# A change to a kernel

A Trainium2 kernel in raw Bass. Each change is traced through the code before it is run; then its result is given, and at the end why.

## The inputs

From the reference program:

~~~python
D_MODEL = 1024
BATCH = 1
SEQ = 1024
DEPTH = 1
A_GROUPS = 4
A_GROUP_CH = 128
A_CHUNK = 128
A_WIDTH = A_GROUPS * A_GROUP_CH
B_HEADS = 4
B_HEAD_DIM = 128
B_CONV = 4
B_CHUNK = 64
B_WIDTH = B_HEADS * B_HEAD_DIM
C_PATTERNS = ((128, 1), (512, 4), (2048, 16))
C_GROUPS = 3
C_HEADS = 4
C_HEAD_DIM = 128
C_BLOCK = 128
C_WIDTH = C_HEADS * C_HEAD_DIM
C_QK_W = C_GROUPS * C_WIDTH
REL_BUCKETS = 32
REL_MAX_DIST = 2048
N_BRANCH = 3
BRANCH_W = 512
N_IN = 2 * A_WIDTH + 4 * B_WIDTH + 2 * B_HEADS + 2 * C_QK_W + C_WIDTH + N_BRANCH * D_MODEL
MOE_GROUPS = 4
MOE_EXPERTS_PER_GROUP = 8
MOE_EXPERTS = MOE_GROUPS * MOE_EXPERTS_PER_GROUP
MOE_TOPK = 2
MOE_FF = 512
MOE_BLOCK = 128
EPS = 1e-6
kernel_name = 'hybrid_gated_parallel_mixers_hier_moe'
~~~

The reference program's inputs, by name, type and shape:

~~~text
x: float32 [1, 1024, 1024]
norm_mix_g: float32 [1, 1024]
w_in: float32 [1, 1024, 9736]
a_ln_g: float32 [1, 512]
a_ln_b: float32 [1, 512]
a_w_s: float32 [1, 4, 128, 128]
a_b_s: float32 [1, 4, 128]
b_conv_w: float32 [1, 4, 1536]
b_a_log: float32 [1, 4]
b_dt_bias: float32 [1, 4]
b_norm_g: float32 [1, 128]
rel_bias: float32 [32, 12]
w_branch: float32 [1, 3, 512, 1024]
w_out: float32 [1, 1024, 1024]
norm_ffn_g: float32 [1, 1024]
w_group: float32 [1, 1024, 4]
w_expert: float32 [1, 1024, 32]
w1: float32 [1, 32, 1024, 512]
w3: float32 [1, 32, 1024, 512]
w2: float32 [1, 32, 512, 1024]
final_norm_g: float32 [1024]
~~~

## The kernel

This version passes the check below. Parts that the changes do not touch are left out, as marked.

~~~python
import math
from contextlib import ExitStack
import numpy as np
import concourse.bass as bass
from concourse import mybir
F32 = mybir.dt.float32
F32R = mybir.dt.float32r
I32 = mybir.dt.int32
ALU = mybir.AluOpType
ACT = mybir.ActivationFunctionType
AX = mybir.AxisListType.X
P = 128
T = 1024
# ... lines 14 to 100 left out
def build(nc, x, w_in_t, w_first, g_mix, a_ws_t, a_bs, a_gb, sel, relb, conv_w, b_hv, b_ng, b_masks, w_br, w_o, g_ffn, w_r, iotas, tok_ids, w_e, g_fin, out):
    ctx = ExitStack()
    with ctx:
# ... lines 104 to 109 left out
        ident = const("ident", [P, P])
        ones = const("ones", [P, P])
# ... lines 112 to 163 left out
        ps = [psum[:, b * HALF:(b + 1) * HALF] for b in range(8)]
# ... lines 165 to 327 left out
        def bheads(ap2):
            return ap2.rearrange("p (a n) -> p a n", a=1).to_broadcast([P, NH, P])
# ... lines 330 to 473 left out
        ybs = nc.dram_tensor("expert_rows", [2 * T, D], F32).ap()
# ... lines 475 to 490 left out
        s_ys = sem("expert_rows_stored")
# ... lines 492 to 535 left out
        def _(sp):
# ... lines 537 to 667 left out
        def _(pool):
            pool.memset(ident[:], 0.0).then_inc(s_cst, 1)
            pool.wait_ge(s_cst, 1)
            pool.affine_select(out=ident[:], in_=ident[:], compare_op=ALU.not_equal, fill=1.0, base=0,
                               pattern=[[-1, P]], channel_multiplier=1).then_inc(s_cst, 1)
            pool.memset(ones[:], 1.0).then_inc(s_cst, 1)
            pool.wait_ge(s_cst, 3)
            pool.memset(a_one[:], 1.0).then_inc(s_amask, 1)
            pool.wait_ge(s_amask, 1)
            pool.wait_ge(s_aload, 16 * 5)
            pool.memset(c_relb[REL_BUCKETS:REL_BUCKETS + 1, :], 1.0).then_inc(s_amask, 1)
            pool.wait_ge(s_amask, 2)
            pool.affine_select(out=aw[:], in_=aw[:], compare_op=ALU.is_ge, fill=0.0, base=0,
                               pattern=[[0, NH], [1, P]], channel_multiplier=-1).then_inc(s_amask, 1)
            pool.wait_ge(s_fr, 5)
            pool.dma_start(frs, c_fr[:]).then_inc(s_frd, 16)
            for n in range(NCONV):
                pool.wait_ge(s_bsilu, n + 1)
                pool.dma_start(bc_d[n * HD:(n + 1) * HD, :], co[:, n % 2]).then_inc(s_cvst[n % 2], 16)
            pool.wait_ge(s_ay, 2 * NH)
            pool.dma_start(ys[0:NC, :].rearrange("(g p) t -> p g t", p=P), a_u[:]).then_inc(s_yast, 16)
            def keys(h):
                if h:
                    pool.wait_ge(s_lg, 8 * h)
                for g in range(3):
                    pool.dma_start(c_k[:, g], pt[row_k(g, h):row_k(g, h) + HD, :]).then_inc(s_ck, 16)
            def table(h):
                if h:
                    pool.wait_ge(s_lb, 8 * h)
                at = 0
                for g in range(3):
                    n = BAND_COLS[g]
                    pool.dma_start(c_tab[:, BAND_AT[g]:BAND_AT[g] + n],
                                   bass.AP(tensor=frs.tensor, offset=(4 * g + h) * BIAS_LEN + at,
                                           ap=[[1, P], [1, n]])).then_inc(s_ctab, 16)
                    at += n + P - 1
            def queries(j):
                h, qt = j // 8, j % 8
                if j >= 3:
                    pool.wait_ge(s_lg, j - 2)
                for g in range(3):
                    pool.dma_start(c_q[:, j % 3, g], pt[row_q(g, h):row_q(g, h) + HD, qt * P:(qt + 1) * P]).then_inc(s_cq[j % 3], 16)
            def head_stored(h):
                pool.wait_ge(s_yo, 2 * h + 2)
                pool.dma_start(ys[2 * NC + h * HD:2 * NC + (h + 1) * HD, :], c_yt[:]).then_inc(s_ycst, 16)
            pool.wait_ge(s_rwb, 1)
            pool.dma_start(rows_d.rearrange("(a r) n -> r a n", a=2), rowsb[:]).then_inc(s_rwd, 16)
            pool.wait_ge(s_frd, 16)
            pool.wait_ge(s_yast, 16)
            pool.wait_ge(s_bss, NQ)
            for u in range(2):
                pool.wait_ge(s_cvst[u], 16 * NCONV // 2)
            for h in range(NH):
                if h % 2 == 0:
                    for i in range(13 + 6 * h, 16 + 6 * h):
                        pool.wait_ge(s_st[i % RING], 16 * (i // RING + 1))
                keys(h)
                table(h)
                for qt in range(8):
                    queries(8 * h + qt)
                    if h and qt == 5:
                        head_stored(h - 1)
            head_stored(NH - 1)
            pool.wait_ge(s_ycst, 16 * NH)
            pool.wait_ge(s_rwd, 16)
            phase_done(pool, "pool")
            for h in front:
                pool.sem_clear(h)
            pool.sem_inc(s_clr, 1)
            pool.wait_ge(s_q2, NT)
            pool.memset(pz[:], 0.0)
            pool.memset(xb[:], 0.0).then_inc(s_rix, 1)
            pool.wait_ge(s_rix, 1)
            last_row = pool.to_reg(2 * T - 1)
            def gather(b, at):
                pool.indirect_dma_start(out=xb[:], out_offset=None, in_=h2s,
                                        in_offset=bass.IndirectOffsetOnAxis(ap=at, axis=0),
                                        bounds_check=last_row, oob_is_err=False).then_inc(s_xb, 16)
            def next_gather(b):
                pool.wait_ge(s_xb, b * 16)
                pool.wait_ge(s_tx, b * 2)
                pool.tensor_copy(bidx[:], ridx[:, bass.ds(b, 1)])
                pool.drain()
                gather(b, bidx[:])
            def store(b, first=False):
                if not first:
                    pool.wait_ge(s_ys, b * 16)
                pool.wait_ge(s_ye, b * 2 + 2)
                pool.tensor_copy(aidx[:], ridx[:, bass.ds(b, 1)])
                pool.drain()
                pool.indirect_dma_start(out=ybs, out_offset=bass.IndirectOffsetOnAxis(ap=aidx[:], axis=0), in_=yb[:],
                                        in_offset=None, bounds_check=last_row, oob_is_err=False).then_inc(s_ys, 16)
            pool.wait_ge(s_rd1, TABLE_READ)
            for u in range(2):
                pool.wait_ge(s_x2d[u], 16 * NT)
            gather(0, ridx[:, 0:1])
            next_gather(1)
            next_gather(2)
            next_gather(3)
            store(0, True)
            with pool.Fori(2, NX - 2) as b:
                next_gather(b + 2)
                store(b - 1)
            for b in range(NX - 3, NX):
                store(b)
            pool.wait_ge(s_rd1, OVER_READ)
            nb = pool.value_load(bexp[0:1, N_OVER:N_OVER + 1], min_val=NX, max_val=NX + N_OVER)
            with pool.Fori(NX, NX + N_OVER) as b:
                with pool.If(b < nb):
                    pool.wait_ge(s_ys, b * 16)
                    pool.tensor_copy(aidx[:], ridx[:, bass.ds(b, 1)])
                    pool.drain()
                    gather(b, aidx[:])
                    pool.wait_ge(s_ye, b * 2 + 2)
                    pool.tensor_tensor(pz[:], pz[:], pz[:], ALU.add)
                    pool.drain()
                    pool.indirect_dma_start(out=ybs, out_offset=bass.IndirectOffsetOnAxis(ap=aidx[:], axis=0), in_=yb[:],
                                            in_offset=None, bounds_check=last_row, oob_is_err=False).then_inc(s_ys, 16)
            pool.wait_ge(s_ys, 16 * NX)
            phase_done(pool, "pool")
        @block.scalar
        def _(act):
            junk = psum[:, 6 * HALF:8 * HALF]
            def x_squares(t):
                act.wait_ge(s_xin[t], 16)
                if t:
                    act.wait_ge(s_ss0, t)
                nc.scalar.activation(junk, xs[:, t], ACT.Square, accum_out=ss[:, t:t + 1]).then_inc(s_ss0, 1)
            def x_root(n):
                act.wait_ge(s_ms0, n + 1)
                nc.scalar.activation(rs[:, 4 * n:4 * n + 4], ss[:, 4 * n:4 * n + 4], ACT.Sqrt).then_inc(s_rt0, 1)
            def w_high(c):
                act.wait_ge(s_wraw, 16 * (c + 1))
                if c >= 2:
                    act.wait_ge(s_grp, groups_done(c - 2))
                nc.scalar.copy(chunk_cols(w_h[:, c % 2], c), chunk_cols(wraw, c)).then_inc(s_wh, 1)
            def h_high(t):
                for q in range(2):
                    n = 2 * t + q
                    act.wait_ge(s_xt, n + 1)
                    nc.scalar.copy(hT_h[:, 4 * q:4 * q + 4, t * P:(t + 1) * P], banks4(2 + n % 4)).then_inc(s_hh, 1)
            def evacuate(n):
                c, g = chunk_group(n)
                bank = ps[n % 2]
                two = bank.rearrange("p (a n) -> p a n", a=2)
                act.wait_ge(s_grp, n + 1)
                if c == 0:
                    nc.scalar.copy(cv[:, g, CW:2 * CW], bank[:, 0:CW])
                    nc.scalar.copy(ba[:, g], bank[:, CW:CWX]).then_inc(s_ev, 1)
                elif c < CH_VA:
                    nc.scalar.copy(cv[:, 2 * g:2 * g + 2, 0:CW], two).then_inc(s_ev, 1)
                elif c < CH_U:
                    for a in range(2):
                        t = 2 * g + a
                        ins = nc.scalar.activation(av[:, t, (c - CH_VA) * CW:(c - CH_VA + 1) * CW], two[:, a], ACT.Gelu_apprx_tanh,
                                                   accum_out=a_sum2[:, c - CH_VA, t:t + 1])
                    ins.then_inc(s_ev, 1)
                elif c < CH_B:
                    nc.scalar.activation(a_u[:, 2 * (c - CH_U) + g // 2, (g % 2) * HALF:(g % 2 + 1) * HALF], bank,
                                         ACT.Gelu_apprx_tanh).then_inc(s_ev, 1)
                else:
                    r = 2 * (c - CH_B) + g // 2
                    if g % 2 == 0 and r >= RING:
                        old = r - RING
                        if old < KEPT_BLOCKS:
                            act.wait_ge(s_bconv, old + 1)
                        else:
                            act.wait_ge(s_st[old % RING], 16 * ((old - KEPT_BLOCKS) // RING + 1))
                    o = stage[:, r % RING, (g % 2) * HALF:(g % 2 + 1) * HALF]
                    if CH_Z <= c < CH_QK:
                        nc.scalar.activation(o, bank, ACT.Silu).then_inc(s_ev, 1)
                    elif CH_QK <= c < CH_GATE and (c - CH_QK) % 6 < 3:
                        nc.scalar.copy(o.rearrange("p (a n) -> p a n", a=4), banks4(n % 2)[:, :, ::-1]).then_inc(s_ev, 1)
                    else:
                        nc.scalar.copy(o, bank).then_inc(s_ev, 1)
            def v_squares(t):
                act.wait_ge(s_amu, 1)
                if t:
                    act.wait_ge(s_asq, t)
                nc.scalar.activation(ps[6], av[:, t], ACT.Square, bias=a_sum[:, t:t + 1], accum_out=a_sq[:, t:t + 1]).then_inc(s_asq, 1)
            def conv_silu(n):
                act.wait_ge(s_bconv, n + 1)
                nc.scalar.activation(co[:, n % 2], co[:, n % 2], ACT.Silu).then_inc(s_bsilu, 1)
                if n < NQ:
                    act.wait_ge(s_bsilu, n + 1)
                    if n >= 2:
                        act.wait_ge(s_bss, n - 1)
                    nc.scalar.activation(b_sq[:, n % 2], co[:, n % 2], ACT.Square).then_inc(s_bsq, 1)
            def small_act(part):
                if part == 0:
                    act.wait_ge(s_bload, 64)
                    nc.scalar.activation(eb[:], ba[:, :, 0:NH], ACT.Exp, scale=-1.0).then_inc(s_bn, 1)
                    nc.scalar.activation(ea[:], b_hvt[:, 0], ACT.Exp).then_inc(s_bn, 1)
                    act.wait_ge(s_bm, 1)
                    nc.scalar.activation(xn[:], xn[:], ACT.Exp).then_inc(s_bn, 1)
                elif part == 1:
                    act.wait_ge(s_bm, 3)
                    nc.scalar.activation(xl[:], xu[:], ACT.Ln).then_inc(s_bn, 1)
                    nc.scalar.activation(qr[:], qs[:], ACT.Ln).then_inc(s_bn, 1)
                    act.wait_ge(s_bn, 5)
                    nc.scalar.activation(qr[:], qr[:], ACT.Exp, scale=-0.5).then_inc(s_bn, 1)
# ... lines 869 to 1086 left out
            def rows_out(b, first):
                if not first:
                    act.wait_ge(s_ys, b * 16)
# ... lines 1090 to 1144 left out
        def _(dve):
# ... lines 1146 to 1210 left out
            per_tok = lambda ap: ap.rearrange("p (a n) -> p a n", a=1).to_broadcast([P, NT, NH])
# ... lines 1212 to 1357 left out
            def first_inverse(t):
# ... lines 1359 to 1361 left out
                nv.tensor_tensor(Di[:, t % 4], Di[:, t % 4], bheads(ident[:]), ALU.add).then_inc(s_d1, 1)
# ... lines 1363 to 1559 left out
            def first_of(oh_ap, vals, mx, S, n):
                g = S.stop - S.start
                c, least = cand[:, S, 0:n], cm[:, S]
                r.link(nv.tensor_tensor(c, vals, mx.to_broadcast([P, g, n]), ALU.is_equal))
                r.link(nv.scalar_tensor_tensor(c, c, -1000.0, iot[:, 0:n].rearrange("p (a n) -> p a n", a=1).to_broadcast([P, g, n]),
                                               ALU.mult, ALU.add))
                r.link(nv.tensor_reduce(least, c, axis=AX, op=ALU.min))
                r.link(nv.tensor_tensor(oh_ap, c, least.to_broadcast([P, g, n]), ALU.is_equal))
# ... lines 1568 to 1571 left out
            def route(n):
# ... lines 1573 to 1575 left out
                of_group = goh[:, S].rearrange("p t (g a) -> p t g a", a=1).to_broadcast([P, g, 4, 8])
# ... lines 1577 to 1586 left out
                for a in range(2):
                    r.link(nv.tensor_tensor(r4(O[:, a, S]), of_group,
                                            oh[:, a, S].rearrange("p t (a e) -> p t a e", a=1).to_broadcast([P, g, 4, 8]), ALU.mult))
                r.link(nv.tensor_tensor(Osum[:, S], O[:, 0, S], O[:, 1, S], ALU.add))
                assert r.n == ONE_HOTS[n], r.n
                r.link(nv.tensor_tensor(ohb[:, :, S], O[:, :, S],
                                        tids[:, S].rearrange("p t (a n) -> p a t n", n=1).to_broadcast([P, 2, g, NX]), ALU.mult))
# ... lines 1594 to 1599 left out
            def placed(n):
# ... lines 1601 to 1605 left out
                r.link(nv.tensor_tensor(dtmp[:, :, 0:g], O[:, :, S], ranks.to_broadcast([P, 2, g, NX]), ALU.mult))
# ... lines 1607 to 1609 left out
                for_pairs = dsum[:, :, S].rearrange("p a (t n) -> p a t n", n=1).to_broadcast([P, 2, g, P])
                r.link(nv.tensor_tensor(o[:, 0:2 * g].rearrange("p (a t) n -> p a t n", a=2), for_pairs,
                                        iotp[:].rearrange("p (a t n) -> p a t n", a=1, t=1).to_broadcast([P, 2, g, P]), ALU.is_equal))
# ... lines 1613 to 1616 left out
            def overflow():
                r.link(nv.memset(opre[:], 0.0))
                r.link(nv.tensor_tensor(gd[:], lg[:, :, 0:4], gm[:].to_broadcast([P, NT, 4]), ALU.subtract))
# ... lines 1620 to 1632 left out
                r.link(nv.tensor_tensor(otmp[:], O[:], opadf[:].rearrange("p (a t n) -> p a t n", a=1, t=1).to_broadcast([P, 2, NT, NX]), ALU.mult))
# ... lines 1634 to 1641 left out
                pairs = lambda ap, n: ap.rearrange("p a (t n) -> p (a t) n", n=1).to_broadcast([P, 2 * NT, n])
                along = lambda ap, n: ap.rearrange("p (a n) -> p a n", a=1).to_broadcast([P, 2 * NT, n])
                r.link(nv.tensor_tensor(ohb_over[:], pairs(ofhi[:, 1], N_OVER), along(iotp[:, 0:N_OVER], N_OVER), ALU.is_equal))
                r.link(nv.tensor_tensor(ohb_over[:].rearrange("p (a t) n -> p a t n", a=2), ohb_over[:].rearrange("p (a t) n -> p a t n", a=2),
                                        tids[:].rearrange("p t (a n) -> p a t n", n=1).to_broadcast([P, 2, NT, N_OVER]), ALU.mult))
# ... lines 1647 to 1649 left out
                r.link(nv.tensor_tensor(bcmp[:], ends.rearrange("p (a n) -> p a n", a=1).to_broadcast([P, N_OVER, NX]),
                                        iot[:, 32:32 + N_OVER].rearrange("p (n a) -> p n a", a=1).to_broadcast([P, N_OVER, NX]), ALU.is_le))
# ... lines 1652 to 1757 left out
        def _(pe):
            mm = nc.tensor.matmul
            pe.wait_ge(s_cst, 3)
            def x_transposed(t):
                pe.wait_ge(s_xn, t + 1)
                for q in range(2):
# ... lines 1764 to 1766 left out
                    for j in range(4):
                        k = 4 * q + j
                        ins = nc.tensor.transpose(ps[2 + n % 4][:, j * P:(j + 1) * P], xs[:, t, k * P:(k + 1) * P], ident[:])
# ... lines 1770 to 1799 left out
            def bias_products():
# ... lines 1801 to 1803 left out
                for b in range(5):
                    w = min(HALF, BIAS_LEN - b * HALF)
                    mm(ps[2 + b][0:12, 0:w], c_relb[:], c_sel[:, b * HALF:b * HALF + w], start=True, stop=True).then_inc(s_frmm, 1)
            def gated_sums(n):
# ... lines 1808 to 1812 left out
                for a in range(4):
                    o = ps[2 + n % 4][:, a * P:(a + 1) * P]
                    mm(o, av[:, 4 * q + a, g * HD:(g + 1) * HD], aw[:, g], start=True, stop=False)
                    ins = mm(o, a_one[:], a_bias[:, g * HD:(g + 1) * HD], start=False, stop=True)
                ins.then_inc(s_asv, 1)
            def square_sums(n):
                pe.wait_ge(s_bsq, n + 1)
                for t in range(NT):
                    ins = mm(ps[7][:, t * NQ + n:t * NQ + n + 1], b_sq[:, n % 2, t * P:(t + 1) * P], ones[:, 0:1], start=True, stop=True)
                ins.then_inc(s_bss, 1)
            def gate_sums():
                pe.wait_ge(s_bm, 4)
                pe.wait_ge(s_asq, NT)
                for n, m in enumerate((U_INCL, ones)):
                    ins = mm(ps[6][:, n * NT * NH:(n + 1) * NT * NH].rearrange("p (t n) -> p t n", n=NH), m[:], b_g[:],
                             start=True, stop=True)
                ins.then_inc(s_bgc, 1)
            def row_scales():
                pe.wait_ge(s_bm, 6)
                n = NT // 2 * N_ROWS
                for a in range(2):
                    ins = nc.tensor.transpose(ps[6][0:n, a * P:(a + 1) * P],
                                              SMr[:, a * (NT // 2):(a + 1) * (NT // 2)].rearrange("p t n -> p (t n)"), ident[:])
                ins.then_inc(s_rwt, 1)
            def logits(j):
                h, qt = j // 8, j % 8
                n, off, w = widths(qt)
                if qt == 0:
                    pe.wait_ge(s_ck, 48 * (h + 1))
                pe.wait_ge(s_cq[j % 3], 48 * (j // 3 + 1))
                if j:
                    pe.wait_ge(s_lb, j)
                else:
                    pe.wait_ge(s_ay, 2 * NH)
                for g in range(3):
                    at, key, left = off[g], (qt + 1 - n[g]) * P, n[g] * P
                    while left:
                        m = min(left, HALF - at % HALF)
                        ins = mm(psum[:, 2 * HALF + at:2 * HALF + at + m], c_q[:, j % 3, g], c_k[:, g, key:key + m], start=True, stop=True)
                        at, key, left = at + m, key + m, left - m
                ins.then_inc(s_lg, 1)
            def probs_transposed(j, r):
                qt, w = j % 8, widths(j % 8)[2]
                done = rounds_done(j) - rounds(j) + r
                pe.wait_ge(s_pa, j + 1)
                if done:
                    pe.wait_ge(s_pt2, done)
                else:
                    pe.wait_ge(s_rwb, 1)
                for k in range(4 * r, min(4 * r + 4, qt + 1)):
                    ins = nc.tensor.transpose(ps[6][:, (k - 4 * r) * P:(k - 4 * r + 1) * P],
                                              c_lg[:, j % 2, w - (qt + 1 - k) * P:w - (qt - k) * P], ident[:])
                ins.then_inc(s_tp, 1)
            def values(j):
                h, qt = j // 8, j % 8
                pe.wait_ge(s_pt2, rounds_done(j))
                if j:
                    pe.wait_ge(s_yc, j)
                if h:
                    pe.wait_ge(s_yo, 2 * (h - 1) + min(qt, 2))
                for k in range(qt + 1):
                    ins = mm(ps[7][:, 0:HD], c_pt[:, j % 2, k * P:(k + 1) * P], cv[:, k, h * HD:(h + 1) * HD], start=k == 0, stop=k == qt)
                ins.then_inc(s_pv, 1)
            def turn_rows(h, r, j):
                pe.wait_ge(s_yc, j + 1)
                if h + r:
                    pe.wait_ge(s_yo, 2 * h + r)
                for a in range(4):
                    ins = nc.tensor.transpose(ps[7][:, a * P:(a + 1) * P], c_rows[:, h % 2, 4 * r + a], ident[:])
                ins.then_inc(s_yt, 1)
            x_transposed(0)
            x_transposed(1)
            for t in range(NT):
                first_chunk(t)
                if t + 2 < NT:
                    x_transposed(t + 2)
            for n in range(FIRST_GROUPS, N_SLOT):
                j, phase = (n - C_SLOT) // 2, (n - C_SLOT) % 2
                step = 0 <= j < 8 * NH
                half_group(n, 0)
                if phase == 0 and 0 <= j + 1 < 8 * NH:
                    logits(j + 1)
                if step and phase == 0:
                    probs_transposed(j, 0)
                if step and phase == 1:
                    values(j)
                half_group(n, 1)
                if step and phase == 0 and rounds(j) == 2:
                    probs_transposed(j, 1)
                if phase == 1 and j >= 8 and j % 8 < 2:
                    turn_rows(j // 8 - 1, j % 8, min(j, 8 * NH - 1))
                if n == BIAS_SLOT:
                    bias_products()
                if A_SV_SLOT <= n < A_SV_SLOT + 2 * NH:
                    gated_sums(n - A_SV_SLOT)
                k = n - first_slot(CH_B) - 5
                if k >= 0 and k % 2 == 0 and k // 2 < NQ:
                    square_sums(k // 2)
                if n == SMALL_SLOT + 5:
                    gate_sums()
                if n == SMALL_SLOT + 9:
                    row_scales()
            phase_done(pe, "pe")
            def key_products(t):
                b = 6 if t == 1 else 4
                pe.wait_ge(s_rsc, 2 * t + 1)
                if t >= 2:
                    pe.wait_ge(s_d1, t)
                for h in range(NH):
                    ins = mm(banks4(b)[:, h], kn[:, k_slot(t), h], qn[:, t % 2, h], start=True, stop=True)
                ins.then_inc(s_kk, 1)
                pe.wait_ge(s_rsc, 2 * t + 2)
                if t >= 2:
                    pe.wait_ge(s_kd, 2 * t)
                if t >= 6 and t % 2 == 0:
                    pe.wait_ge(s_n1, t - 4)
                for h in range(NH):
                    ins = mm(banks4(b + 1)[:, h], kn[:, k_slot(t), h], kbn[:, t % 2, h], start=True, stop=True)
                ins.then_inc(s_kk, 1)
            def kv_transposed(t):
                b = 6 if t == 1 else 4
                pe.wait_ge(s_al, 2 * t + 1)
                for h in range(NH):
                    ins = nc.tensor.transpose(banks4(b)[:, h], kn[:, k_slot(t), h], ident[:])
                ins.then_inc(s_kv, 1)
                pe.wait_ge(s_al, 2 * t + 2)
                for h in range(NH):
                    ins = nc.tensor.transpose(banks4(b + 1)[:, h], kqv[:, t % 2, 2 * NH + h], ident[:])
                ins.then_inc(s_kv, 1)
            def lower_transposed(t):
                b = 6 if t == 1 else 4
                pe.wait_ge(s_al, 2 * t + 2)
                pe.wait_ge(s_kd, 2 * t + 1)
                for h in range(NH):
                    ins = nc.tensor.transpose(banks4(b)[:, h], LT[:, t % 4, h], ident[:])
                ins.then_inc(s_lt, 1)
            def level_product(i, l, u):
                t = 2 * i + u
                if l == 1:
                    pe.wait_ge(s_d1, t + 1)
                    if i:
                        pe.wait_ge(s_d, 12 * (i - 1) + 11 + u)
                else:
                    pe.wait_ge(s_d, 12 * i + 2 * (l - 2) + u + 1)
                for h in range(NH):
                    ins = mm(banks4(u)[:, h], LT[:, t % 4, h], Di[:, t % 4, h], start=True, stop=True)
                ins.then_inc(s_pp, 1)
            def inverse_transposed(i, l, u):
                t = 2 * i + u
                for h in range(NH):
                    ins = nc.tensor.transpose(banks4(2 + u)[:, h], Di[:, t % 4, h], ident[:])
                ins.then_inc(s_tr, 1)
            def level_correction(i, l, u):
                t, n = 2 * i + u, 12 * i + 2 * (l - 1) + u + 1
                pe.wait_ge(s_p, n)
                pe.wait_ge(s_r, n)
                for h in range(NH):
                    r, p = Ri[:, t % 4, h], Pm[:, u, h]
                    ins = mm(banks4(u)[:, h], *((r, p) if l < LEVELS - 1 else (p, r)), start=True, stop=True)
                ins.then_inc(s_x, 1)
            def state_read(t):
                pe.wait_ge(s_su, t + 1)
                if t == 0:
                    pe.wait_ge(s_d1, 2)
                for h in range(NH):
                    ins = mm(banks4(6)[:, h], kn[:, k_slot(t), h], S[:, h], start=True, stop=True)
                ins.then_inc(s_ks, 1)
            def v_new(t):
                pe.wait_ge(s_t, t + 1)
                pe.wait_ge(s_d, 12 * (t // 2) + 11 + t % 2)
                if t == 0:
                    pe.wait_ge(s_kd, 4)
                else:
                    pe.wait_ge(s_oe, t)
                if t >= 2 and t % 2 == 0:
                    pe.wait_ge(s_n1, t - 1)
                for h in range(NH):
                    ins = mm(banks4(7)[:, h], Ri[:, t % 4, h], tv[:, t % 2, h], start=True, stop=True)
                ins.then_inc(s_v, 1)
            def o_product(t):
                pe.wait_ge(s_vn, t + 1)
                pe.wait_ge(s_qd, t + 1)
                for h in range(NH):
                    mm(banks4(7)[:, h], S[:, h], qdec[:, t % 6, h], start=True, stop=False)
                    ins = mm(banks4(7)[:, h], vn[:, t % 2, h], AT[:, t % 6, h], start=False, stop=True)
                ins.then_inc(s_o, 1)
            def state_product(t):
                for h in range(NH):
                    ins = mm(banks4(6)[:, h], kdec[:, t % 6, h], vn[:, t % 2, h], start=True, stop=True)
                ins.then_inc(s_sm, 1)
            def o_means(t):
# ... lines 2004 to 2013 left out
                mm(ps[b], ones[:], o_sq[:, t % 2].rearrange("p h n -> p (h n)"), start=True, stop=True).then_inc(s_on, 1)
# ... lines 2015 to 2068 left out
            o_product(NT - 1)
            branch_half(0)
            o_means(NT - 1)
            for n in range(1, 6 * NB):
                branch_half(n)
            def out_half(t, r):
                tile, cols = slice(t * P, (t + 1) * P), slice(r * HALF, (r + 1) * HALF)
                if t >= 2:
                    pe.wait_ge(s_x2, 2 * (t - 2) + r + 1)
                if r == 0 and t == 4:
                    pe.wait_ge(s_ml, 2 * KD)
                for k in range(KD):
                    if t == 0 and r == 0:
                        pe.wait_ge(s_wol, k + 1)
                        pe.wait_ge(s_ml, 2 * k + 1)
                    ins = mm3(ps[4 + 2 * (t % 2) + r], m_h[:, k, tile], m_l[:, k, tile], wo_h[:, k, cols], wo_l[:, k, cols],
                              k == 0, k == KD - 1)
                ins.then_inc(s_po, 1)
            def h2_transposed(t):
                pe.wait_ge(s_xn2, t + 1)
                if t == 0:
                    pe.wait_ge(s_mg, 6 * NB)
                for q in range(2):
                    if t:
                        pe.wait_ge(s_h2, 2 * (t - 1) + q + 1)
                    for j in range(4):
                        k = 4 * q + j
                        ins = nc.tensor.transpose(ps[q][:, j * P:(j + 1) * P], xn2[:, t % 2, k * P:(k + 1) * P], ident[:])
                    ins.then_inc(s_t2, 1)
            def router(t):
                if t == 0:
                    pe.wait_ge(s_rc, 16 * 6)
                pe.wait_ge(s_h2, 2 * t + 2)
                if t:
                    pe.wait_ge(s_rd1, LOGITS_READ[t - 1])
                for k in range(KD):
                    ins = mm(ps[2][:, t * 36:(t + 1) * 36], h2T[:, t % 2, k], wr[:, k], start=k == 0, stop=k == KD - 1)
                ins.then_inc(s_rm, 1)
            def ranks(n):
                t0, t1 = ROUTE_GROUPS[n]
                pe.wait_ge(s_rd1, ONE_HOTS[n])
                mm(ps[3][:, t0 * NX:t1 * NX], strict[:], Osum[:, t0:t1].rearrange("p t n -> p (t n)"), start=True, stop=False)
                if n:
                    mm(ps[3][:, t0 * NX:t1 * NX].rearrange("p (t n) -> p t n", n=NX), ones[:],
                       acc[:, n - 1:n].to_broadcast([P, t1 - t0, NX]), start=False, stop=False)
                for t in range(t0, t1 - 1):
                    ins = mm(ps[3][:, (t + 1) * NX:t1 * NX].rearrange("p (t n) -> p t n", n=NX), ones[:],
                             Osum[:, t:t + 1].to_broadcast([P, t1 - 1 - t, NX]), start=False, stop=t == t1 - 2)
                ins.then_inc(s_rk, 1)
            def row_table(n):
                t0, t1 = ROUTE_GROUPS[n]
                pe.wait_ge(s_rd1, PLACED[n])
                for a in range(2):
                    for t in range(t0, t1):
                        o = ohp_last if n == 2 else ohp
                        ins = mm(ps[2][:, 320 + n * NX:320 + (n + 1) * NX], o[:, a * (t1 - t0) + t - t0], ohb[:, a, t],
                                 start=a == 0 and t == t0, stop=a == 1 and t == t1 - 1)
                ins.then_inc(s_rta, 1)
            def counts():
                o = ps[3][:, NT * NX:(NT + 1) * NX]
                mm(o, ones[:], acc[:, 1], start=True, stop=False)
                mm(o, ones[:], Osum[:, NT - 2], start=False, stop=False)
                mm(o, ones[:], Osum[:, NT - 1], start=False, stop=True).then_inc(s_cnt, 1)
            def overflow_table():
                pe.wait_ge(s_rd1, OVER_PLACED)
                for n in range(2 * NT):
                    ins = mm(ps[7][:, 0:N_OVER], ohp_over[:, n], ohb_over[:, n], start=n == 0, stop=n == 2 * NT - 1)
                ins.then_inc(s_ovt, 1)
            for t in range(NT):
                out_half(t, 0)
                if t:
                    h2_transposed(t - 1)
                if t == 6:
                    row_table(0)
                out_half(t, 1)
                if t:
                    router(t - 1)
                if t == 4:
                    ranks(0)
            ranks(1)
            h2_transposed(NT - 1)
            row_table(1)
            router(NT - 1)
            ranks(2)
            row_table(2)
            counts()
            def up(b):
                pe.wait_ge(s_xl, b * 2 + 2)
                for c in range(4):
                    pe.wait_ge(s_el13, b * 4 + (c + 1))
                    if c % 2 == 0 and not (isinstance(b, int) and b == 0):
                        pe.wait_ge((s_si, s_hd)[c // 2], b)
                    for kk in range(4):
                        k, cols = 4 * (c % 2) + kk, slice(kk * FF, (kk + 1) * FF)
                        ins = mm3(ps[2 + c // 2], xT_h[:, k], xT_l[:, k], e_h[:, c, cols], e_l[:, c, cols], k == 0, k == KD - 1)
                    ins.then_inc(s_e13, 1)
            def rows_transposed(b, peeled):
                pe.wait_ge(s_xb, b * 16 + 16)
                for r in range(2):
                    if not peeled:
                        pe.wait_ge(s_xl, b * 2 + (r - 1))
                    for j in range(4):
                        k = 4 * r + j
                        ins = nc.tensor.transpose(ps[r][:, j * P:(j + 1) * P], xb[:, k * P:(k + 1) * P], ident[:])
                    ins.then_inc(s_tx, 1)
            def down(b, at=4):
                pe.wait_ge(s_hl2, b + 1)
                if not (isinstance(b, int) and b == 0):
                    pe.wait_ge(s_ye, b * 2)
                for c in range(4, 6):
                    pe.wait_ge(s_el2, b * 2 + (c - 3))
                    for kk in range(2):
                        k = 2 * (c - 4) + kk
                        for r in range(2):
                            cols = slice(kk * D + r * HALF, kk * D + (r + 1) * HALF)
                            ins = mm3(ps[4 + r], hT2_h[:, k], hT2_l[:, k], e_h[:, at + c - 4, cols], e_l[:, at + c - 4, cols], k == 0, k == 3)
                    ins.then_inc(s_e2, 1)
            def hidden_transposed(b):
                pe.wait_ge(s_hd, b + 1)
                if not (isinstance(b, int) and b == 0):
                    pe.wait_ge(s_hl2, b)
                for k in range(4):
                    ins = nc.tensor.transpose(banks4(6)[:, k], hid[:, k * P:(k + 1) * P], ident[:])
                ins.then_inc(s_th, 1)
            rows_transposed(0, True)
            up(0)
            overflow_table()
            rows_transposed(1, False)
            hidden_transposed(0)
            up(1)
            rows_transposed(2, False)
            down(0)
            hidden_transposed(1)
            with pe.Fori(2, NX - 1) as b:
                up(b)
                rows_transposed(b + 1, False)
                down(b - 1)
                hidden_transposed(b)
            up(NX - 1)
            down(NX - 2)
            hidden_transposed(NX - 1)
            down(NX - 1, at=0)
            pe.wait_ge(s_rd1, OVER_READ)
            nb = pe.value_load(bexp[0:1, N_OVER:N_OVER + 1], min_val=NX, max_val=NX + N_OVER)
            with pe.Fori(NX, NX + N_OVER) as b:
                with pe.If(b < nb):
                    rows_transposed(b, False)
                    up(b)
                    hidden_transposed(b)
                    down(b)
            phase_done(pe, "pe")
def delta_masks():
    a, b = np.arange(P)[:, None], np.arange(P)[None, :]
    masks = [1.0 * (a <= b), np.where(a <= b, 0.0, NEG)]
    for l in range(LEVELS):
        n = 1 << l
        m = (a // (2 * n) == b // (2 * n)) & (a // n % 2 == 1) & (b // n % 2 == 0)
        masks.append(np.where(m, 1.0 if l else -1.0, 0.0))
    return np.ascontiguousarray(np.stack(masks, axis=1).astype(np.float32))
def layout_w_in(w):
    at = [6152, 512, 768, 0, 256] + list(range(1024, 3072, CW))
    for hp in range(2):
        for col in (3080, 4616):
            at += [col + g * NC + hp * CW for g in range(3)]
    at += list(range(6664, 9736, CW))
    first = np.concatenate([w[:, 6408:6664], w[:, 3072:3080]], axis=1)
    rest = np.stack([w[:, a:a + CW] for a in at])
    return (np.ascontiguousarray(first.reshape(KD, P, CWX).transpose(1, 0, 2)),
            np.ascontiguousarray(rest.reshape(-1, KD, P, CW).transpose(0, 2, 1, 3)))
def layout_experts(w1, w3, w2):
    out = np.empty((w1.shape[0], 6, 2, P, D), np.float32)
    for at, w in ((0, w1), (2, w3)):
        out[:, at:at + 2] = w.reshape(-1, 2, 2, 2, P, NC).transpose(0, 1, 2, 4, 3, 5).reshape(-1, 2, 2, P, D)
    out[:, 4:6] = w2.reshape(-1, 2, 2, P, D)
    return out
def router_constants():
    c = np.zeros((P, 96 + 2 * P), np.float32)
    c[:, 0:32] = np.arange(32)
    c[:, 32:80] = P * np.arange(48)
    c[:, 96:96 + P] = np.arange(P)[:, None] < np.arange(P)[None, :]
    c[:, 96 + P:] = np.arange(P)
    return c
def kernel(**inputs):
    import concourse.bacc as bacc
    from concourse.bass_utils import run_bass_kernel_spmd
    a = {n: np.asarray(v) for n, v in inputs.items()}
    lay = np.ascontiguousarray
    w = a["w_in"][0]
    w_first, w_rest = layout_w_in(w)
    rows = dict(
        x=a["x"][0],
        w_in_t=w_rest,
        w_first=w_first,
        g_mix=lay(np.broadcast_to(a["norm_mix_g"][0], (P, D))),
        a_ws_t=lay(a["a_w_s"][0].transpose(2, 0, 1)),
        a_bs=lay(a["a_b_s"][0].reshape(1, NC)),
        a_gb=lay(np.broadcast_to(np.stack([a["a_ln_g"][0], a["a_ln_b"][0]]), (P, 2, NC))),
        sel=bucket_selector(),
        relb=a["rel_bias"],
        conv_w=lay(a["b_conv_w"][0].reshape(4, 3 * NH, P).transpose(2, 1, 0)),
        b_hv=lay(np.broadcast_to(np.stack([a["b_a_log"][0], a["b_dt_bias"][0]]), (P, 2, NH))),
        b_ng=lay(a["b_norm_g"][0].reshape(P, 1)),
        b_masks=delta_masks(),
        w_br=lay(a["w_branch"][0].reshape(3, NH, P, D // P, P).transpose(0, 3, 2, 1, 4)),
        w_o=lay(a["w_out"][0].reshape(KD, P, D)),
        g_ffn=lay(np.broadcast_to(a["norm_ffn_g"][0], (P, D))),
        w_r=lay(np.concatenate([a["w_group"][0], a["w_expert"][0]], axis=1).reshape(KD, P, 36).transpose(1, 0, 2)),
        iotas=router_constants(),
# ... lines 2277 to 2286 left out
~~~

## The check

Each version is built for the chip and then run in the instruction-level simulator with its race detector on. The run must end, and the outputs must be finite and agree with the reference within bounds. A version can fail by a data race, a semaphore race, a deadlock, NaN or inf, wrong values, a read of memory that it has not written, or a refusal by the build. The simulator fills memory that was never written with NaN and refuses most reads of bytes that still belong to an earlier tile.

## Change 1, to the kernel above

~~~diff
--- before.py
+++ after.py
@@ -756,7 +756,7 @@
                 pool.tensor_copy(aidx[:], ridx[:, bass.ds(b, 1)])
                 pool.drain()
                 pool.indirect_dma_start(out=ybs, out_offset=bass.IndirectOffsetOnAxis(ap=aidx[:], axis=0), in_=yb[:],
-                                        in_offset=None, bounds_check=last_row, oob_is_err=False).then_inc(s_ys, 16)
+                                        in_offset=None, bounds_check=last_row, oob_is_err=False, compute_op=ALU.add).then_inc(s_ys, 16)
             pool.wait_ge(s_rd1, TABLE_READ)
             for u in range(2):
                 pool.wait_ge(s_x2d[u], 16 * NT)
@@ -782,7 +782,7 @@
                     pool.tensor_tensor(pz[:], pz[:], pz[:], ALU.add)
                     pool.drain()
                     pool.indirect_dma_start(out=ybs, out_offset=bass.IndirectOffsetOnAxis(ap=aidx[:], axis=0), in_=yb[:],
-                                            in_offset=None, bounds_check=last_row, oob_is_err=False).then_inc(s_ys, 16)
+                                            in_offset=None, bounds_check=last_row, oob_is_err=False, compute_op=ALU.add).then_inc(s_ys, 16)
             pool.wait_ge(s_ys, 16 * NX)
             phase_done(pool, "pool")
         @block.scalar
~~~

### Trace

1. The diff has two hunks.
   - Hunk one, in `store(b)`, adds `compute_op=ALU.add` to the indirect scatter of `yb` into `ybs`. It touches DRAM `expert_rows` `[2048, 1024]` F32, `aidx`, and the increment on `s_ys`.
   - Hunk two makes the same addition in the overflow loop `Fori(NX, NX + N_OVER)`. Neither hunk moves a wait or an increment.

2. Is an accumulating indirect DMA legal on this queue? Both are issued by `pool.indirect_dma_start`, which is the software descriptor path. The Trainium skill's page "DMA: Bandwidth & Descriptors" allows per-element accumulation only when the DMA is issued from GpSimd, and it names the accumulate-add scatter. Source `yb[:]` is in SBUF. `ybs` is declared F32; the declaration of `yb` is left out. On the printed lines no engine rule is broken. The keyword's spelling cannot be settled from these lines and remains a small build risk.

3. Do the semaphore counts change? The increment is still 16. `store(0, True)` skips the `s_ys` wait, waits `s_ye >= 2`, and brings `s_ys` to 16. `store(1)`, in the Fori trip b=2, waits `s_ys >= 16` and `s_ye >= 4`. A middle trip, b=10, calls `store(9)`, which waits `s_ys >= 144` and `s_ye >= 20`. The peeled tail ends with `store(NX - 1)`, which waits `s_ys >= 16*(NX-1)`, and the final wait is `pool.wait_ge(s_ys, 16 * NX)`. Every value is reached exactly as before, so no hang comes from this.

4. Can two accumulates overlap in `ybs`? An add reads its destination and writes it later, so another access to the same row in between would be lost. `pool.wait_ge(s_ys, b * 16)` stands before each scatter except the first. In the overflow loop the same wait opens the trip, before the gather and the scatter. At most one scatter is in flight, and full completion of the previous one is waited for. Serialisation closes this one.

5. Can one scatter name the same row twice? Table entries come from `ohb`, built as one-hot times `tids`, one entry for each (choice, token) pair. `bounds_check=last_row` is 2047 and `oob_is_err=False`, so entries beyond it are dropped. The full construction of `ridx` is left out. The visible form suggests 2048 distinct pair rows, each stored once. In that case the plain store needed no previous contents: the first touch of every row was its only write.

6. What does the added operation read? For the scatter at b=0 each valid row r now becomes `ybs[r] + yb[p]`, where it used to become `yb[p]`. So `ybs[r]` needs a value before `store(0, True)`. The declaration is `ybs = nc.dram_tensor("expert_rows", [2 * T, D], F32).ap()`, with no input kind and no data. It is scratch DRAM.

7. Who writes `ybs` before b=0? On the pool queue, the DMAs before it write `frs`, `bc_d`, `ys`, `rows_d`, the attention buffers and `xb`. The zero fills are `pool.memset(pz[:], 0.0)` and `pool.memset(xb[:], 0.0)`; both go to other buffers, and the second clears the gather target. The waits before the first store are `s_rd1` at `TABLE_READ`, `s_x2d` and `s_ye`, none of which is named for a clear of `expert_rows`. The only semaphore printed for that tensor is `s_ys`, named `"expert_rows_stored"`, which counts the scatters. The `sp` body is left out, so a clear there cannot be excluded by sight. The plain store had no use for one, and no printed wait is named for one.

8. The first trip can now be followed with numbers. Unwritten DRAM holds NaN in the simulator. For a valid r at b=0, `NaN + yb[p] = NaN` is written back. The same happens at b=1, at b=10 and at b=NX-1, because each row is reached for the first time there. Rows placed by the overflow loop fare alike. The reader of `ybs` is left out. By the tensor's name, its rows are the expert results to be combined into the output, so the NaN would reach `out`, unless the simulator stops earlier at the read itself.

9. Does hunk two add a distinct fault? It runs only for `b < nb`, after `store(NX - 1)` was issued, and `pool.wait_ge(s_ys, b * 16)` is met at b=NX. It repeats the same uninitialised read later, so it is not met first.

10. Weighing: order, counts and engine legality hold. The certain fault on the printed lines is that the add takes its old operand from scratch DRAM never written, from the first scatter on. The likeliest report is NaN on the way or in the output; a report of an unwritten read is the near alternative. A hidden zero fill, or DRAM that starts at zero, would let it pass, with less weight. The forecast is a failure by NaN.

Verdict before the run: it produces NaN or inf (chance of passing: 10 in 100).

### Result

The version produced NaN or inf.

~~~text
NonfiniteError: expert_rows has 262144 nan elements, 100%
~~~

## Trying a fix

Steps 6 to 8 found this fault. The message names `expert_rows`, the tensor behind `ybs`, with 262144 NaN elements, 100% of those it counts. The repair must zero all `2 * T` rows and order the fill before `store(0, True)`; `xb` is already a cleared source until `gather(0, ...)`.

~~~diff
--- before.py
+++ after.py
@@ -739,4 +739,6 @@
             pool.memset(xb[:], 0.0).then_inc(s_rix, 1)
             pool.wait_ge(s_rix, 1)
+            for i in range(2 * T // P):
+                pool.dma_start(ybs[i * P:(i + 1) * P, :], xb[:]).then_inc(s_xb, 16)
             last_row = pool.to_reg(2 * T - 1)
             def gather(b, at):
@@ -745,5 +747,5 @@
                                         bounds_check=last_row, oob_is_err=False).then_inc(s_xb, 16)
             def next_gather(b):
-                pool.wait_ge(s_xb, b * 16)
+                pool.wait_ge(s_xb, b * 16 + 2 * T // P * 16)
                 pool.wait_ge(s_tx, b * 2)
                 pool.tensor_copy(bidx[:], ridx[:, bass.ds(b, 1)])
@@ -761,4 +763,5 @@
             for u in range(2):
                 pool.wait_ge(s_x2d[u], 16 * NT)
+            pool.wait_ge(s_xb, 2 * T // P * 16)
             gather(0, ridx[:, 0:1])
             next_gather(1)
@@ -2164,5 +2167,5 @@
                     ins.then_inc(s_e13, 1)
             def rows_transposed(b, peeled):
-                pe.wait_ge(s_xb, b * 16 + 16)
+                pe.wait_ge(s_xb, b * 16 + 16 + 2 * T // P * 16)
                 for r in range(2):
                     if not peeled:
~~~

Sixteen DMAs of 128 rows fill all 2048 rows from zeroed `xb`. Waiting for `s_xb >= 256` orders them before the first gather overwrites `xb` and before any scatter adds. Both printed later waits on `s_xb` rise by 256, so the first gather is still awaited, now at 272. The main risk is a left-out waiter on `s_xb`, which would pass early; a hidden duplicate row or a shape mismatch is less likely. No semaphore or buffer is added. Chance of passing: 82 in 100.

The patched version passed the check.

The run confirms that zeroed rows make the adds finite and that the shifted `s_xb` counts hold; the patched version was not run on a chip. It cures the fault and keeps both hunks; the fill reaches the overflow rows too, though no run tested that hunk alone. The first gather now waits for the fill, because both use `xb`. "must zero all `2 * T` rows and order the fill before `store(0, True)`" is too strong: each row needs its zero only before its own first add.

## Why change 1 failed

The deciding rule is in the Trainium skill's "DMA: Bandwidth & Descriptors": an accumulate reads its destination and writes it later. The check supplies the other half, since unwritten memory holds NaN. Before the change the plain store protected these lines: it overwrote each row it named and needed no old contents. A chip can be harmed too, since the add takes whatever the DRAM held; this was not run on a chip.

The trace in hindsight. The forecast was right. Steps 6 to 8 decided it. The list of waits in step 7 is incomplete: `s_q2`, `s_rix`, and `s_xb` and `s_tx` in `next_gather`, are also waited for before the first store, and none of them is printed as ordering a clear of `expert_rows`. Its list of zero fills also leaves out `pool.memset(ident[:], 0.0)`, which does not touch `expert_rows` either. Step 7 rested on the left-out `sp` body, step 5 on the left-out construction of `ridx`, and step 8 on the left-out reader.

The first result settles that the build accepted the keyword and that no clear gave `expert_rows` usable contents. The count in the message is 256 rows of 1024, while one scatter from 128 partitions covers 131072 elements at most. It likely fits a read of two rows for each of 128 tokens, but the message names no instruction.

The patched version keeps both adds and passes with a zero fill, which bears out the missing old operand as the fault.

To carry over. When a DMA store gains an accumulate operation, find the write that initialises each element it names, and what orders that write before the first add to that element; a scratch tensor that was only ever overwritten by the stores that gain the add has none.
